# A change to a kernel

A Trainium2 kernel in Tile. Each change is traced through the code before it is run; then its result is given, and at the end why.

## The inputs

From the reference program:

~~~python
D_MODEL = 1024
BATCH = 1
SEQ = 512
DEPTH = 2
N_META = 16
CONV_GROUPS = 8
CONV_GROUP_DIM = 64
D_CONV = CONV_GROUPS * CONV_GROUP_DIM
CONV_WIDTH = 3
MLA_HEADS = 8
QK_NOPE = 64
QK_ROPE = 32
V_HEAD = 64
Q_LORA = 256
KV_LORA = 128
D_MLA = MLA_HEADS * V_HEAD
ROPE_BASE = 10000.0
Q_BLOCK = 128
NEG_INF = -1e30
D_FF = 2816
N_BRANCH = 2
ALPHA = (2 * DEPTH) ** 0.25
BETA = (8 * DEPTH) ** -0.25
LN_EPS = 1e-5
RMS_EPS = 1e-6
IN_SPLITS = (D_CONV, D_CONV, D_CONV, Q_LORA, KV_LORA, QK_ROPE, D_MODEL, D_MODEL)
D_IN = sum(IN_SPLITS)
kernel_name = 'hybrid_shortconv_mla_macaron_deepnorm'
_drawn_inputs = setup_inputs
def setup_inputs(seed: int = 0) -> dict:
    key = jax.random.key(seed)
    ks = jax.random.split(key, 18)
    L = DEPTH
    def dense(k, shape, scale=1.0):
        return jax.random.normal(k, shape, jnp.float32) * (scale * shape[-2] ** -0.5)
    def near_one(k, shape):
        return 1.0 + 0.02 * jax.random.normal(k, shape, jnp.float32)
    def small(k, shape):
        return 0.02 * jax.random.normal(k, shape, jnp.float32)
    return {
        'x': jax.random.normal(ks[0], (BATCH, SEQ, D_MODEL), jnp.float32),
        'meta_tokens': jax.random.normal(ks[1], (N_META, D_MODEL), jnp.float32),
        'ffn1_w_up': dense(ks[2], (L, D_MODEL, 2 * D_FF)),
        'ffn1_w_down': dense(ks[3], (L, D_FF, D_MODEL), BETA),
        'mix_w_in': dense(ks[4], (L, D_MODEL, D_IN)),
        'mix_b_gate': small(ks[5], (L, N_BRANCH, D_MODEL)),
        'conv_w': dense(ks[6], (L, CONV_WIDTH, D_CONV)),
        'q_norm_g': near_one(ks[7], (L, Q_LORA)),
        'w_uq': dense(ks[8], (L, Q_LORA, MLA_HEADS * (QK_NOPE + QK_ROPE))),
        'kv_norm_g': near_one(ks[9], (L, KV_LORA)),
        'w_ukv': dense(ks[10], (L, KV_LORA, MLA_HEADS * (QK_NOPE + V_HEAD))),
        'w_br_conv': dense(ks[11], (L, D_CONV, D_MODEL)),
        'w_br_mla': dense(ks[12], (L, D_MLA, D_MODEL)),
        'w_o': dense(ks[13], (L, D_MODEL, D_MODEL), BETA),
        'ffn2_w_up': dense(ks[14], (L, D_MODEL, 2 * D_FF)),
        'ffn2_w_down': dense(ks[15], (L, D_FF, D_MODEL), BETA),
        'ln_g': near_one(ks[16], (L, 3, D_MODEL)),
        'ln_b': small(ks[17], (L, 3, D_MODEL)),
    }
def setup_inputs(seed=0):
    import zlib
    import numpy as np
    out = dict(_drawn_inputs(seed))
    spreads = {}
    factors = {'meta_tokens': 2.675, 'mix_b_gate': 8.0, 'q_norm_g': 8.0, 'kv_norm_g': 8.0}
    for name, (base, spread) in spreads.items():
        noise = np.random.default_rng([zlib.crc32(name.encode()), seed]).standard_normal(out[name].shape)
        drawn = base * np.exp(spread * noise) if base else spread * noise
        out[name] = __import__('jax').numpy.asarray(drawn.astype(out[name].dtype))
    for name, factor in factors.items():
        out[name] = (out[name] * factor).astype(out[name].dtype)
    return out
~~~

## The kernel

This version passes the check below. Parts that the changes do not touch are left out, as marked.

~~~python
# ... lines 1 to 4 stand in the diff
from concourse import mybir
from concourse.masks import make_identity
from concourse._compat import with_exitstack
F32 = mybir.dt.float32
F32R = mybir.dt.float32r
BF16 = mybir.dt.bfloat16
I32 = mybir.dt.int32
AF = mybir.ActivationFunctionType
ALU = mybir.AluOpType
AX = mybir.AxisListType
P = 128
D = 1024
KD = D // P
KH = KD // 2
SEQ = 512
META = 16
T = SEQ + META
DEPTH = 2
D_FF = 2816
# ... lines 24 to 27 left out
ALPHA2 = 2.0 * (2 * DEPTH) ** 0.25
LN_EPS4 = 4.0 * 1e-5
RMS_EPS = 1e-6
# ... lines 31 to 41 stand in the diff
def trunk(ctx: ExitStack, tc: tile.TileContext, x, meta, f1_up, f1_dn, w_in, b_gate, conv_w, qn_g, w_uq,
          kvn_g, w_ukv, w_bc, w_bm, w_o, f2_up, f2_dn, ln_g, ln_b, rope, out):
    nc = tc.nc
    V, S, G, PE = nc.vector, nc.scalar, nc.gpsimd, nc.tensor
    const = ctx.enter_context(tc.tile_pool(name="const", bufs=1))
# ... lines 47 to 57 stand in the diff
        S.copy(hi, src)
        V.tensor_tensor(lo, src, hi.bitcast(F32), op=ALU.subtract)
    def mm3(ps, lhs, rhs, first, last, more=False):
        PE.matmul(ps, lhsT=lhs[0], rhs=rhs[0], start=first, stop=False, skip_group_check=more)
        PE.matmul(ps, lhsT=lhs[0], rhs=rhs[1], start=False, stop=False, skip_group_check=more)
        PE.matmul(ps, lhsT=lhs[1], rhs=rhs[0], start=False, stop=last, skip_group_check=more)
    def raw_tile(pool=rawp):
        return pool.tile([P, 1024], F32, name="raw")
# ... lines 66 to 68 left out
    def load(src, kc, cols, pool=rawp):
        raw = raw_tile(pool)[:, :kc * cols].rearrange("p (k c) -> p k c", c=cols)
        nc.sync.dma_start(raw, src.rearrange("(k p) c -> p k c", p=P))
        return raw
    def operand(raw, pool=wp):
# ... lines 74 to 81 stand in the diff
    make_identity(nc, idb)
    ones = const.tile([P, P], F32, name="ones")
    G.memset(ones, 1.0 / D)
    strip = const.tile([P, 256], BF16, name="strip")
    G.memset(strip, 0.0)
    G.affine_select(out=strip, in_=strip, pattern=[[1, 256]], compare_op=ALU.is_ge, fill=NEG, base=-P,
                    channel_multiplier=-1)
    strip2 = const.tile([P, 256], BF16, name="strip2")
    G.memset(strip2, 0.0)
    G.affine_select(out=strip2, in_=strip2, pattern=[[-1, 256]], compare_op=ALU.is_ge, fill=NEG, base=0,
                    channel_multiplier=1)
    lastm = const.tile([P, 16], BF16, name="lastm")
    G.memset(lastm, 0.0)
    G.affine_select(out=lastm, in_=lastm, pattern=[[1, 16]], compare_op=ALU.is_ge, fill=NEG, base=112,
                    channel_multiplier=-1)
    G.affine_select(out=lastm, in_=lastm, pattern=[[0, 16]], compare_op=ALU.is_ge, fill=NEG, base=-112,
# ... lines 98 to 150 stand in the diff
                PE.matmul(ps[0:n, at + 2 * i:at + 2 * i + 2], lhsT=a[:, i * n:(i + 1) * n], rhs=ones[:, 0:2],
                          start=j == 0, stop=j == len(parts) - 1)
        return ps[0:n, at:at + 2 * nt].rearrange("p (i c) -> p i c", c=2)[:, :, 0]
    def spread(c, n, nt, act, ps):
        ps = ps[:, :n * nt]
        for i in range(nt):
            dg = tmp(n)[0:n]
            if act:
                S.activation(dg, idf[0:n, 0:n], AF.Copy, scale=c[:, i:i + 1])
            else:
                V.tensor_scalar(dg, idf[0:n, 0:n], c[:, i:i + 1], None, op0=ALU.mult)
            PE.matmul(ps[:, i * n:(i + 1) * n], lhsT=ones[0:n, :], rhs=dg, start=True, stop=True)
        return ps
    def rsqrt(v, n, nt, by=float(D)):
        y, t, u = small(n, nt), small(n, nt), small(n, nt)
        V.tensor_scalar(y.bitcast(I32), v.bitcast(I32), 1, None, op0=ALU.logical_shift_right)
        V.tensor_scalar(y.bitcast(I32), y.bitcast(I32), -1.0, float(0x5f3759df), op0=ALU.mult, op1=ALU.add)
        V.tensor_tensor(t, y, y, op=ALU.mult)
        V.scalar_tensor_tensor(t, t, -0.5, v, op0=ALU.mult, op1=ALU.mult)
        V.scalar_tensor_tensor(y, t, 1.5, y, op0=ALU.add, op1=ALU.mult)
        V.tensor_tensor(t, y, y, op=ALU.mult)
        V.scalar_tensor_tensor(t, t, 0.375, v, op0=ALU.mult, op1=ALU.mult)
        V.scalar_tensor_tensor(u, t, -1.25, t, op0=ALU.add, op1=ALU.mult)
        V.tensor_scalar(u, u, by / 0.375, 1.875 * by, op0=ALU.mult, op1=ALU.add)
        V.tensor_tensor(y, u, y, op=ALU.mult)
        return y
    class Norm:
        def __init__(self, idx, pool):
            self.idx, self.pool, self.sums, self.y = idx, pool, {}, {}
        def shift_by(self, q0, w):
            ps = psum()[:, :w]
            PE.matmul(ps, lhsT=ones, rhs=r[:, 0, q0:q0 + w], start=True, stop=True)
            s = tmp(w)
            V.tensor_scalar(s, ps, float(KD), None, op0=ALU.mult)
            return s
        def add(self, m, q0, w):
            rm = r[:, m, q0:q0 + w]
            sq = tmp(w)
# ... lines 189 to 228 stand in the diff
        return rm
    def project(ps, u, nk, rhs, q0, w):
        for k in range(nk):
            mm3(ps, (u[0][:, k, :], u[1][:, k, :]), (rhs[0][:, k, q0:q0 + w], rhs[1][:, k, q0:q0 + w]),
                k == 0, k == nk - 1)
    def combos(hv, th, tl):
# ... lines 235 to 267 stand in the diff
        g1, u2, u1, g2 = [load(w_up[k * 512:(k + 1) * 512, c:c + 256], KH, 256, pool)
                          for k, c, pool in ((0, f * P, rawp), (1, D_FF + f * P, fp), (0, D_FF + f * P, rawp),
                                             (1, f * P, rawp))]
        x1a, x2a, x2b = [[t[:, k0:k0 + KH, q:q + w] for t in (xh, xl)] for k0, q in ((0, qa), (KH, qa), (KH, qb))]
        t1, t2, t3, nt4 = [[t[:, i, :, :w] for t in (th, tl)] for i in range(4)]
        def product(ps, u, xs, first):
            for j in range(2):
# ... lines 275 to 283 stand in the diff
        s1 = raw_tile(fp).rearrange("p (k c) -> p k c", c=256)
        V.tensor_tensor(s1, u1, u2, op=ALU.add)
        V.tensor_tensor(u1, g1, u1, op=ALU.subtract)
        V.tensor_tensor(g1, s1, g1, op=ALU.subtract)
# ... lines 288 to 295 stand in the diff
            S.activation(sg[j], pa[j], AF.Silu)
        product(pb, operand(u1), t3, False)
        for j in range(2):
            V.tensor_tensor(u3s[j], pb[j], m1[j], op=ALU.add)
# ... lines 300 to 311 stand in the diff
            S.activation(u2s[j], u2s[j], AF.Silu)
            V.tensor_tensor(u2s[j], u2s[j], u3s[j], op=ALU.mult)
            split(hh[:, qb:qb + w], hl[:, qb:qb + w], u2s[j])
        return hs
# ... lines 316 to 367 stand in the diff
            n = len(hs)
# ... lines 369 to 383 stand in the diff
                    G.tensor_tensor(rm, rm, shifts[part], op=ALU.subtract)
                else:
                    rm = r[:, m, q0:q0 + w]
# ... lines 387 to 404 stand in the diff
                if ci == 0 and mp == 0 and part == 0:
                    for i in range(4):
                        t0 = META + i * P
                        for half in range(2):
                            ps = psum2()
                            for kk in range(4):
                                k = half * 4 + kk
                                xf = tmp(P)
                                V.tensor_tensor(xf, xh[:, k, t0:t0 + P].bitcast(F32),
# ... lines 414 to 439 stand in the diff
                V.bn_aggr(mv, state[i])
                v, nb = small(P, 1), small(P, 1)
                V.tensor_scalar(v, mv[:, 1:2], LN_EPS4, None, op0=ALU.add)
                y = rsqrt(v, P, 1, 1.0)
                V.tensor_scalar(nb, mv[:, 0:1], y, -1.0, op0=ALU.mult, op1=ALU.mult)
                for c in range(2):
                    cs = slice(c * 512, (c + 1) * 512)
                    rc = rt[:, i, cs]
                    S.activation(rc, rc, AF.Identity, scale=y, bias=nb)
# ... lines 449 to 466 stand in the diff
            for q0, w in hv:
                ps = ps_of()[:, :w]
# ... lines 469 to 475 stand in the diff
        for d0, d1, s0 in ((0, 64, 0), (64, 80, 112), (80, 96, 96), (96, 128, 96)):
            split(ukr[0][:, :, d0:d1], ukr[1][:, :, d0:d1], raw[:, :, s0:s0 + d1 - d0])
# ... lines 478 to 501 stand in the diff
            for i in (1, 2):
                V.scalar_tensor_tensor(cs[:, s0:T], u[:, s0 + i:T + i], cw[i], cs[:, s0:T], op0=ALU.mult,
                                       op1=ALU.add)
# ... lines 505 to 510 left out
        kt = [[ap.tile([P, T], F32R, name=f"kt{i}{j}") for j in range(2)] for i in range(2)]
        zt = [ap.tile([P, 5, P], BF16, name="zt0")] * 2
        for i in range(2):
# ... lines 514 to 575 stand in the diff
    def heads_in(l, hv, wi, ap, ckn, cqn, kt, zt, ym, conv):
        qt = [[ap.tile([P, T], F32R, name=f"qt{i}{j}") for j in range(2)] for i in range(2)]
        for i in range(2):
# ... lines 579 to 711 left out
        for pr in range(4):
# ... lines 713 to 718 left out
                maxima(b)
            pys = [scores(b, vals, pr) for b in range(2)]
            normal(pr, pys)
# ... lines 722 to 728 stand in the diff
            tb = {}
            def hold(m, q0, w):
                tb[m, q0] = tmp(w)
                return tb[m, q0]
            gate(l, hv, wi, 1, m2, hold, psum)
            for i, (wbr, y) in enumerate(((w_bc, yc), (w_bm, ym))):
                ub = operand(load(wbr[l][:, m2 * P:(m2 + 2) * P], 4, 256))
                for j in range(2):
                    m = m2 + j
                    for q0, w in hv:
                        ps = psum()[:, :w]
                        project(ps, [t[:, :, j * P:(j + 1) * P] for t in ub], 4, y, q0, w)
                        th = r[:, m, q0:q0 + w] if i == 0 else tb[m, q0]
                        V.scalar_tensor_tensor(th, th, 1.0, ps, op0=ALU.add, op1=ALU.mult)
# ... lines 743 to 749 stand in the diff
            V.tensor_scalar(s, s, ALPHA2, None, op0=ALU.mult)
            for m in range(KD):
                if m:
                    rm = add_x(m, q0, w, G)
                V.scalar_tensor_tensor(rm, rm, ALPHA2, s, op0=ALU.mult, op1=ALU.subtract)
        def proj_o(m, u, q0, w):
            ps = psum()[:, :w]
            project(ps, u, KD, mg, q0, w)
# ... lines 758 to 790 stand in the diff
    f = np.float32
    inv = (f(1.0) / (f(10000.0) ** (np.arange(0, ROPE, 2, dtype=f) / f(ROPE)))).astype(f)
    ang = (np.arange(T, dtype=f)[:, None] * inv[None, :]).astype(f)
# ... lines 794 to 800 left out
    arrays, args = {}, []
# ... lines 802 to 810 left out
~~~

## The check

Each version is built for the chip and then run in the instruction-level simulator with its race detector on. The run must end, and the outputs must be finite and agree with the reference within bounds. A version can fail by a data race, a semaphore race, a deadlock, NaN or inf, wrong values, a read of memory that it has not written, or a refusal by the build. The simulator fills memory that was never written with NaN and refuses most reads of bytes that still belong to an earlier tile. Tile gives a tile its slot at its first write; tiles of one tag take their slots in the order in which the code first writes them, while other ready work may be reordered; a deadlock over slots is found when the kernel is built.

## Change 1, to the kernel above

~~~diff
--- before.py
+++ after.py
@@ -1,4 +1,4 @@
-from contextlib import ExitStack
+from contextlib import ExitStack, contextmanager
 import numpy as np
 import concourse.bass as bass
 import concourse.tile as tile
@@ -31,11 +31,10 @@
 NEG = -1e30
 SCALE = QKD ** -0.5
 FULL = ((0, 256), (256, 272))
-FULL2 = ((0, 272), (272, 256))
 TRIM = ((16, 256), (272, 256))
-EVEN = {FULL: ((0, 264), (264, 264)), FULL2: ((0, 264), (264, 264)), TRIM: TRIM}
-CHUNKS = ((0, 1), (1, 3), (3, 5), (5, 7), (7, 9), (9, 11))
-PLAIN = 2
+EVEN = {FULL: ((0, 264), (264, 264)), TRIM: TRIM}
+CHUNKS = ((0, 2), (2, 4), (4, 6), (6, 7), (7, 9), (9, 11))
+FFN_PS, MIX_PS = 4, 6
 KTILES = (0, 128, 256, 384, 400)
 C_B, C_C, C_H, C_CQ, C_KV, C_KR, C_GA, C_GB = 0, 512, 1024, 1536, 1792, 1920, 1952, 2976
 @with_exitstack
@@ -47,11 +46,19 @@
     tp = ctx.enter_context(tc.tile_pool(name="tmp", bufs=9))
     rawp = ctx.enter_context(tc.tile_pool(name="raw", bufs=4))
     wp = ctx.enter_context(tc.tile_pool(name="wp", bufs=4))
-    psp = ctx.enter_context(tc.tile_pool(name="psp", bufs=6, space=bass.MemoryType.PSUM))
+    banks = []
+    @contextmanager
+    def psum_split(n):
+        with tc.tile_pool(name="psp", bufs=1, space=bass.MemoryType.PSUM, reuse_waits="tile") as pool:
+            banks.append((pool, n))
+            yield
+            banks.pop()
     def psum():
-        return psp.tile([P, 512], F32, name="ps")
+        pool, n = banks[-1]
+        return pool.tile([P, 512], F32, name="ps", bufs=n)
     def psum2():
-        return psp.tile([P, 512], F32, name="pf", bufs=2)
+        pool, n = banks[-1]
+        return pool.tile([P, 512], F32, name="pf", bufs=8 - n)
     def tmp(w=272):
         return tp.tile([P, 272], F32, name="t")[:, :w]
     def split(hi, lo, src):
@@ -74,8 +81,8 @@
         u = unit(pool, raw.shape[1], raw.shape[2])
         split(*u, raw)
         return u
-    def columns(src, c):
-        return operand(load(src[:, c:c + P], KD, P))
+    def columns(src, c, pool=wp):
+        return operand(load(src[:, c:c + P], KD, P), pool)
     idf = const.tile([P, P], F32, name="idf")
     make_identity(nc, idf)
     idb = const.tile([P, P], BF16, name="idb")
@@ -98,53 +105,60 @@
                     channel_multiplier=1)
     cosT = const.tile([P, T], F32, name="cosT")
     sinT = const.tile([P, T], F32, name="sinT")
-    prm = const.tile([P, 208], F32, name="prm")
-    LG, LB, BG, QG, KG, CW, NG = 0, 48, 96, 128, 132, 134, 160
+    prm = const.tile([P, 160], F32, name="prm")
+    LG, LB, BG, QG, KG, CW = 0, 48, 96, 128, 132, 134
     def col(i):
         return prm[:, i:i + 1]
     xh = const.tile([P, KD, T], F32R, name="xh")
     xl = const.tile([P, KD, T], F32R, name="xl")
     r = const.tile([P, KD, T], F32, name="r")
-    with tc.tile_pool(name="xload", bufs=1, reuse_waits="tile") as xp:
+    def tokens_in(xt, c0):
+        for k in range(KD):
+            ps = psum()[:, :256]
+            for i in range(2):
+                PE.transpose(ps[:, i * P:(i + 1) * P], xt[i][:, k * P:(k + 1) * P], idf)
+            split(xh[:, k, c0:c0 + 256], xl[:, k, c0:c0 + 256], ps)
+            yield
+    def load_tokens(pool, i0):
+        xt = [raw_tile(pool) for _ in range(2)]
+        for i in range(2):
+            nc.sync.dma_start(xt[i], x[0, (i0 + i) * P:(i0 + i + 1) * P, :])
+        return xt
+    with tc.tile_pool(name="xload", bufs=1, reuse_waits="tile") as xp, psum_split(4):
         mt = xp.tile([META, D], F32, name="mt")
+        xt = load_tokens(rawp, 0)
         nc.sync.dma_start(mt, meta)
-        xt = [xp.tile([P, D], F32, name=f"xt{i}") for i in range(4)]
-        for i in range(4):
-            nc.sync.dma_start(xt[i], x[0, i * P:(i + 1) * P, :])
-        pa = xp.tile([P, P], F32, name="pa")
-        pb = xp.tile([32, P], F32, name="pb")
-        G.memset(pb, 0.0)
-        nc.scalar.dma_start(pa[0:48, :], ln_g.rearrange("l s (m p) -> (l s m) p", p=P))
-        nc.scalar.dma_start(pa[48:96, :], ln_b.rearrange("l s (m p) -> (l s m) p", p=P))
-        nc.scalar.dma_start(pa[96:128, :], b_gate.rearrange("l s (m p) -> (l s m) p", p=P))
-        nc.scalar.dma_start(pb[0:4, :], qn_g.rearrange("l (m p) -> (l m) p", p=P))
-        nc.scalar.dma_start(pb[4:6, :], kvn_g)
-        nc.scalar.dma_start(pb[6:30, :], conv_w.rearrange("l s (m p) -> (l s m) p", p=P))
-        nc.scalar.dma_start(cosT, rope[0])
-        nc.scalar.dma_start(sinT, rope[1])
+        for _ in tokens_in(xt, META):
+            pass
         pm = psum()
         for k in range(KD):
             PE.transpose(pm[:, k * META:(k + 1) * META], mt[:, k * P:(k + 1) * P], idf[0:META, 0:META])
-        pv = pm[:, 0:KD * META].rearrange("p (k c) -> p k c", c=META)
-        split(xh[:, :, 0:META], xl[:, :, 0:META], pv)
-        S.copy(r[:, :, 0:META], pv)
-        for h in range(2):
-            for k in range(KD):
-                ps = psum()[:, :256]
-                for i in range(2):
-                    PE.transpose(ps[:, i * P:(i + 1) * P], xt[2 * h + i][:, k * P:(k + 1) * P], idf)
-                c0 = META + h * 256
-                split(xh[:, k, c0:c0 + 256], xl[:, k, c0:c0 + 256], ps)
-                S.copy(r[:, k, c0:c0 + 256], ps)
+        split(xh[:, :, 0:META], xl[:, :, 0:META], pm[:, 0:KD * META].rearrange("p (k c) -> p k c", c=META))
+    def rest_in(pool):
+        xt = load_tokens(pool, 2)
+        pa, pb = tmp(P), tmp(P)[0:32]
+        G.memset(pb, 0.0)
+        for dst, src in ((pa[0:48], ln_g.rearrange("l s (m p) -> (l s m) p", p=P)),
+                         (pa[48:96], ln_b.rearrange("l s (m p) -> (l s m) p", p=P)),
+                         (pa[96:128], b_gate.rearrange("l s (m p) -> (l s m) p", p=P)),
+                         (pb[0:4], qn_g.rearrange("l (m p) -> (l m) p", p=P)), (pb[4:6], kvn_g),
+                         (pb[6:30], conv_w.rearrange("l s (m p) -> (l s m) p", p=P)),
+                         (cosT, rope[0]), (sinT, rope[1])):
+            nc.gpsimd.dma_start(dst, src)
+        yield
+        yield from tokens_in(xt, META + 256)
         ps = psum()
         PE.transpose(ps[:, 0:P], pa, idf)
         PE.transpose(ps[:, P:P + 32], pb, idf[0:32, 0:32])
         V.tensor_copy(prm[:, 0:160], ps[:, 0:160])
         V.tensor_scalar(prm[:, BG:BG + 32], prm[:, BG:BG + 32], 0.5, None, op0=ALU.mult)
-        V.tensor_scalar(prm[:, NG:NG + 48], prm[:, LG:LG + 48], -1.0, None, op0=ALU.mult)
-    TOKENS = {256: (128, 2), 264: (88, 3), 272: (68, 4)}
+        for m in range(KD):
+            V.tensor_tensor(r[:, m, :], xh[:, m, :].bitcast(F32), xl[:, m, :].bitcast(F32), op=ALU.add)
+            if m % 4 == 3:
+                yield
+    TOKENS = {256: (128, 2), 272: (68, 4)}
     def small(n, nt):
-        return tp.tile([P, 4], F32, name="sm", bufs=8)[0:n, 0:nt]
+        return tp.tile([P, 8], F32, name="sm", bufs=8)[0:n, 0:nt]
     def token_sums(ps, at, parts, n, nt):
         for i in range(nt):
             for j, a in enumerate(parts):
@@ -189,40 +203,47 @@
             S.activation(sq, rm, AF.Square)
             if m == 0:
                 self.sums[q0] = (rm, sq)
-            elif m < KD - 1:
+            else:
                 s, q = self.sums[q0]
-                s2, q2 = s, q
                 if m == 1:
-                    s2, q2 = [self.pool.tile([P, 272], F32, name=n, bufs=1)[:, :w] for n in ("rs", "rq")]
-                    self.sums[q0] = (s2, q2)
+                    self.sums[q0] = [self.pool.tile([P, 272], F32, name=n, bufs=1)[:, :w] for n in ("rs", "rq")]
+                s2, q2 = self.sums[q0]
                 V.tensor_tensor(s2, s, rm, op=ALU.add)
                 G.tensor_tensor(q2, q, sq, op=ALU.add)
-            else:
-                s, q = self.sums[q0]
-                n, nt = TOKENS[w]
-                ps = psum()
-                mean = token_sums(ps, 0, (s, rm), n, nt)
-                ex2 = token_sums(ps, 2 * nt, (q, sq), n, nt)
-                mu, v, my = small(n, nt), small(n, nt), small(n, nt)
-                V.tensor_copy(mu, mean)
-                V.tensor_tensor(v, mu, mu, op=ALU.mult)
-                V.scalar_tensor_tensor(v, ex2, LN_EPS4, v, op0=ALU.add, op1=ALU.subtract)
-                y = rsqrt(v, n, nt)
-                V.tensor_tensor(my, mu, y, op=ALU.mult)
-                self.y[q0] = y, my
-        def spread(self, q0, w):
+        def run(self, q0, w):
+            idx = self.idx
             n, nt = TOKENS[w]
-            y, my = self.y[q0]
-            self.y[q0] = spread(y, n, nt, False, psum2()), spread(my, n, nt, True, psum2())
-        def finish(self, m, q0, w):
-            idx = self.idx
-            y, my = self.y[q0]
-            rm = r[:, m, q0:q0 + w]
-            bt = tmp(w)
-            S.activation(bt, my, AF.Identity, scale=col(NG + idx * KD + m), bias=col(LB + idx * KD + m))
-            V.scalar_tensor_tensor(rm, rm, col(LG + idx * KD + m), y, op0=ALU.mult, op1=ALU.mult)
-            V.tensor_tensor(rm, rm, bt, op=ALU.add)
-            split(xh[:, m, q0:q0 + w], xl[:, m, q0:q0 + w], rm)
+            s, q = self.sums[q0]
+            ps = psum2()
+            mean = token_sums(ps, 0, (s,), n, nt)
+            ex2 = token_sums(ps, 2 * nt, (q,), n, nt)
+            mu, mud, v = small(n, nt), small(n, nt), small(n, nt)
+            V.tensor_copy(mu, mean)
+            V.tensor_scalar(mud, mean, float(D), None, op0=ALU.mult)
+            V.tensor_tensor(v, mu, mu, op=ALU.mult)
+            V.scalar_tensor_tensor(v, ex2, LN_EPS4, v, op0=ALU.add, op1=ALU.subtract)
+            y = rsqrt(v, n, nt)
+            yield
+            mean = tmp(w)
+            S.copy(mean, spread(mud, n, nt, True, psum2()))
+            for m in range(KD):
+                rm = r[:, m, q0:q0 + w]
+                G.tensor_tensor(rm, rm, mean, op=ALU.subtract)
+            yield
+            y = spread(y, n, nt, False, psum2())
+            yield
+            for m in range(KD):
+                rm = r[:, m, q0:q0 + w]
+                hi, lo = [t[:, m, q0:q0 + w] for t in (xh, xl)]
+                g, b = [col(i + idx * KD + m) for i in (LG, LB)]
+                V.scalar_tensor_tensor(rm, rm, g, y, op0=ALU.mult, op1=ALU.mult)
+                if idx % 3:
+                    S.activation(rm, rm, AF.Identity, bias=b)
+                    split(hi, lo, rm)
+                else:
+                    S.activation(hi, rm, AF.Identity, bias=b)
+                    V.scalar_tensor_tensor(lo, rm, b, hi.bitcast(F32), op0=ALU.add, op1=ALU.subtract)
+                yield
     def add_x(m, q0, w, eng):
         rm = r[:, m, q0:q0 + w]
         eng.tensor_tensor(rm, xh[:, m, q0:q0 + w].bitcast(F32), xl[:, m, q0:q0 + w].bitcast(F32), op=ALU.add)
@@ -235,33 +256,52 @@
         (qa, w), (qb, _) = hv
         for k in range(KH):
             a1, b1, a2, b2 = [r[:, m, q:q + w] for m in (k, KH + k) for q in (qa, qb)]
-            G.tensor_tensor(a1, b1, a1, op=ALU.subtract)
-            G.tensor_tensor(b1, b2, b1, op=ALU.subtract)
-            G.tensor_tensor(b2, b2, a1, op=ALU.subtract)
-            G.tensor_tensor(a2, a2, b2, op=ALU.subtract)
-            for i, t in enumerate((a1, b2, b1, a2)):
+            t1, t2, t3, nt4 = [tmp(w) for _ in range(4)]
+            for i, (t, x1, x2) in enumerate(((t1, b1, a1), (t2, b2, t1), (t3, b2, b1), (nt4, a2, t2))):
+                G.tensor_tensor(t, x1, x2, op=ALU.subtract)
                 split(th[:, i, k, :w], tl[:, i, k, :w], t)
-    def up_plain(hp, fp, w_up, f, hv, mid, pending):
-        o = []
-        for c in (f * P, D_FF + f * P):
-            o.append([operand(load(w_up[k * 512:(k + 1) * 512, c:c + 256], KH, 256)) for k in range(2)])
-        hs = [[hp.tile([P, T], F32R, name=n) for n in ("hh", "hl")] for _ in range(2)]
+    def up_start(hp, dp, w_up, hv, pending, th, tl):
+        def half(i, p, pool):
+            c = i * D_FF + 2 * p * P
+            return [operand(load(w_up[k * 512:(k + 1) * 512, c:c + 256], KH, 256), pool) for k in range(2)]
+        def product(o, j, q0, w):
+            ps = psum()[:, :w]
+            for k in range(KD):
+                mm3(ps, [t[:, k % KH, j * P:(j + 1) * P] for t in o[k // KH]], [t[:, k, q0:q0 + w] for t in (xh, xl)],
+                    k == 0, k == KD - 1)
+            return ps
+        hs = [[hp.tile([P, T], F32R, name=n) for n in ("hh", "hl")] for _ in range(4)]
+        def silu(o, j, m, q0, w):
+            ps = product(o, j, q0, w)
+            sg[m, q0] = tmp(w)
+            S.activation(sg[m, q0], ps, AF.Silu)
+        def times(o, j, m, q0, w):
+            ps = product(o, j, q0, w)
+            hh, hl = [t[:, q0:q0 + w] for t in hs[m]]
+            t = sg.pop((m, q0))
+            V.tensor_tensor(t, t, ps, op=ALU.mult)
+            split(hh, hl, t)
+        sg = {}
+        def step(part):
+            if part == 0:
+                next(pending, None)
+        g0, u0, g1 = half(0, 0, wp), half(1, 0, wp), half(0, 1, dp)
+        for part, (q0, w) in enumerate(hv):
+            for j in range(2):
+                silu(g0, j, j, q0, w)
+                step(part)
+                times(u0, j, j, q0, w)
+                step(part)
+            if part == 0:
+                for _ in pending:
+                    pass
+            for j in range(2):
+                silu(g1, j, 2 + j, q0, w)
+        combos(EVEN[hv], th, tl)
+        u1 = half(1, 1, wp)
         for q0, w in hv:
-            for j, (hh, hl) in enumerate(hs):
-                p = [psum()[:, :w] for _ in range(2)]
-                for i in range(2):
-                    for k in range(KD):
-                        mm3(p[i], [t[:, k % KH, j * P:(j + 1) * P] for t in o[i][k // KH]],
-                            [t[:, k, q0:q0 + w] for t in (xh, xl)], k == 0, k == KD - 1)
-                sg = tmp(w)
-                S.activation(sg, p[0], AF.Silu)
-                V.tensor_tensor(sg, sg, p[1], op=ALU.mult)
-                split(hh[:, q0:q0 + w], hl[:, q0:q0 + w], sg)
-            if pending:
-                pending()
-                pending = None
-        for step in mid:
-            step()
+            for j in range(2):
+                times(u1, j, 2 + j, q0, w)
         return hs
     def up_seven(hp, fp, w_up, f, hv, mid, th, tl):
         (qa, w), (qb, _) = hv
@@ -275,9 +315,11 @@
                 for k in range(KH):
                     mm3(ps[j], [t[:, k, j * P:(j + 1) * P] for t in u], [t[:, k, :] for t in xs],
                         first and k == 0, k == KH - 1, not first)
-        pa, pb, pc = [[psum()[:, :w] for _ in range(2)] for _ in range(3)]
+        def pair():
+            return [psum()[:, :w] for _ in range(2)]
         hs = [[hp.tile([P, T], F32R, name=n) for n in ("hh", "hl")] for _ in range(2)]
         m1, u2s, u3s, sg = [[tmp(w) for _ in range(2)] for _ in range(4)]
+        pa, pb = pair(), pair()
         product(pa, operand(g1), x1a, True)
         for j in range(2):
             S.copy(m1[j], pa[j])
@@ -288,8 +330,9 @@
         product(pb, operand(g1), t2, True)
         for j in range(2):
             V.tensor_tensor(u2s[j], pb[j], m1[j], op=ALU.add)
-        product(pc, operand(s1), t1, True)
         mid[0]()
+        if mid[2]:
+            mid[1]()
         product(pa, operand(g2), x2a, False)
         V.tensor_tensor(g2, g2, g1, op=ALU.subtract)
         for j in range(2):
@@ -300,12 +343,22 @@
         product(pb, operand(u2), nt4, False)
         for j in range(2):
             hh, hl = hs[j]
-            V.tensor_tensor(u3s[j], pc[j], u3s[j], op=ALU.add)
             V.tensor_tensor(m1[j], pb[j], m1[j], op=ALU.add)
             V.tensor_tensor(sg[j], sg[j], m1[j], op=ALU.mult)
             split(hh[:, qa:qa + w], hl[:, qa:qa + w], sg[j])
-        mid[1]()
+        if mid[2]:
+            mid[2](hs)
+        pc = pair()
+        product(pc, operand(s1), t1, True)
+        if mid[2]:
+            mid[3]()
+        for j in range(2):
+            V.tensor_tensor(u3s[j], pc[j], u3s[j], op=ALU.add)
+        if not mid[2]:
+            mid[1]()
         product(pc, operand(g2), x2b, False)
+        if mid[2]:
+            mid[3]()
         for j in range(2):
             hh, hl = hs[j]
             V.tensor_tensor(u2s[j], pc[j], u2s[j], op=ALU.add)
@@ -316,52 +369,54 @@
     def ffn(l, w_up, w_dn, idx, hv, pending, tail=None):
         with tc.tile_pool(name="ffn_t", bufs=1, reuse_waits="tile") as ttp, \
                 tc.tile_pool(name="ffn_h", bufs=8, reuse_waits="tile") as hp, \
-                tc.tile_pool(name="ffn_w", bufs=2, reuse_waits="tile") as dp:
+                tc.tile_pool(name="ffn_w", bufs=2, reuse_waits="tile") as dp, psum_split(FFN_PS):
             th, tl = [ttp.tile([P, 4, KH, 264], F32R, name=n) for n in ("th", "tl")]
             norm = Norm(idx, dp)
-            down = tail(dp, ttp) if tail else down_features(hv, norm)
-            def unit_down(ci, hs, mp, pool, parts):
-                f0, n = 2 * CHUNKS[ci][0], len(hs)
-                u = operand(load(w_dn[f0 * P:(f0 + n) * P, mp * 256:(mp + 1) * 256], n, 256), pool)
-                return lambda part: down(ci, hs, mp, u, part)
-            prev = None
-            for ci, (p0, p1) in enumerate(CHUNKS):
-                hs = []
-                todo = []
-                if prev:
-                    todo = [(ci - 1, prev, mp) for mp in range(4)]
-                n = p1 - p0
+            down = tail(dp) if tail else down_features(hv, norm)
+            def weights(ci, mp, pool):
+                f0, f1 = [2 * c for c in CHUNKS[ci]]
+                return load(w_dn[f0 * P:f1 * P, mp * 256:(mp + 1) * 256], f1 - f0, 256, pool)
+            def by_tile(u, n):
+                return [[t[:, k, :] for t in u] for k in range(n)]
+            def steps(ci, hs, mps):
+                def step(_=None):
+                    for mp in mps:
+                        u = by_tile(operand(weights(ci, mp, rawp), dp), len(hs))
+                        for part in range(2):
+                            down(ci, hs, mp, u, part)
+                return step
+            def last_units():
+                for mp in range(4):
+                    raw = weights(last, mp, dp)
+                    if mp < 2:
+                        ds.append(by_tile(operand(raw, dp), 4))
+                    else:
+                        ds.append([])
+                        for k in range(0, 4, 2):
+                            u = [hp.tile([P, T], F32R, name=n)[:, :512].rearrange("p (k c) -> p k c", c=256)
+                                 for n in ("hh", "hl")]
+                            split(*u, raw[:, k:k + 2, :])
+                            ds[mp] += by_tile(u, 2)
+            def down_last(hs, part):
+                for mp in range(4):
+                    down(last, hs, mp, ds[mp], part)
+            def early(now):
+                last_units()
+                down_last(ready + now, 0)
+            ds, last = [], len(CHUNKS) - 1
+            hs = up_start(hp, dp, w_up, hv, pending if l or idx else pending(dp), th, tl)
+            prev = hs
+            for ci, (p0, p1) in enumerate(CHUNKS[1:], 1):
+                ready = []
                 for p in range(p0, p1):
-                    now, todo = todo[:4 // n], todo[4 // n:]
-                    def run(a):
-                        def step():
-                            for args in a:
-                                d = unit_down(*args, dp, None)
-                                for part in range(2):
-                                    d(part)
-                        return step
-                    mid = [run(now[:1]), run(now[1:])]
-                    if p < PLAIN:
-                        hs += up_plain(hp, dp, w_up, 2 * p, hv, mid, pending if p == 0 else None)
-                        if p == 0:
-                            combos(EVEN[hv], th, tl)
-                    else:
-                        hs += up_seven(hp, dp, w_up, 2 * p, EVEN[hv], mid, th, tl)
-                prev = hs
-            tail_units = down.last(ttp)
-            ds = []
-            n = len(prev)
-            f0 = 2 * CHUNKS[-1][0]
-            for mp in range(4):
-                u = [t[:, mp, :n] for t in tail_units]
-                split(*u, load(w_dn[f0 * P:, mp * 256:(mp + 1) * 256], n, 256, dp))
-                ds.append(u)
-            for part in range(2 if not tail else 4):
-                for mp, u in enumerate(ds):
-                    down(len(CHUNKS) - 1, prev, mp, u, part)
-                    if part == 1 and mp == 0 and not tail:
-                        norm.spread(*hv[0])
-            return down.end
+                    mps = ((0, 1), (2, 3)) if p1 - p0 == 1 else ((0,), (1,)) if p == p0 else ((2,), (3,))
+                    mid = [steps(ci - 1, prev, mp) for mp in mps] + ([early, down.step] if p == 10 else [None])
+                    ready += up_seven(hp, dp, w_up, 2 * p, EVEN[hv], mid, th, tl)
+                prev = ready
+            if tail:
+                down.close()
+            down_last(prev, 1)
+            return down.end()
     def down_features(hv, norm):
         def down(ci, hs, mp, u, part):
             q0, w = hv[part]
@@ -369,15 +424,12 @@
             for j in range(2):
                 m = 2 * mp + j
                 final = ci == len(CHUNKS) - 1
-                if final and part == 1 and mp:
-                    for i in range(8 * (2 * mp - 2 + j) // 6, 8 * (2 * mp - 1 + j) // 6):
-                        norm.finish(i, *hv[0])
                 ps = psum()[:, :w] if final else psum2()[:, :w]
                 for k in range(n):
-                    mm3(ps, [t[:, k, j * P:(j + 1) * P] for t in u], [t[:, q0:q0 + w] for t in hs[k]],
+                    mm3(ps, [t[:, j * P:(j + 1) * P] for t in u[k]], [t[:, q0:q0 + w] for t in hs[k]],
                         k == 0, k == n - 1)
                 if ci == 0:
-                    rm = add_x(m, q0, w, V)
+                    rm = r[:, m, q0:q0 + w]
                     V.scalar_tensor_tensor(rm, rm, ALPHA2, ps, op0=ALU.mult, op1=ALU.add)
                     if m == 0:
                         shifts[part] = norm.shift_by(q0, w)
@@ -387,18 +439,24 @@
                     V.tensor_tensor(rm, rm, ps, op=ALU.add)
                 if final:
                     norm.add(m, q0, w)
-        def last(ttp):
-            return [ttp.tile([P, 4, 4, 256], F32R, name=n) for n in ("th", "tl")]
+                    if part:
+                        if m:
+                            step()
+                        if m > 5:
+                            step()
+        def step():
+            if "run" not in state:
+                state["run"] = norm.run(*hv[0])
+            next(state["run"], None)
         def end():
-            norm.spread(*hv[1])
-            for m in range(KD):
-                norm.finish(m, *hv[1])
+            return norm.run(*hv[1])
+        state = {}
         shifts = {}
-        down.last, down.end = last, end
+        down.step, down.end = step, end
         return down
     def down_tokens(l):
         rt = r.rearrange("p k t -> p (k t)")[:, 0:4 * D].rearrange("p (i d) -> p i d", d=D)
-        def make(dp, ttp):
+        def make(dp):
             state = {}
             def down(ci, hs, mp, u, part):
                 last = ci == len(CHUNKS) - 1
@@ -414,26 +472,27 @@
                                                 xl[:, k, t0:t0 + P].bitcast(F32), op=ALU.add)
                                 PE.transpose(ps[:, kk * P:(kk + 1) * P], xf, idf)
                             S.activation(rt[:, i, half * 512:(half + 1) * 512], ps, AF.Copy, scale=ALPHA2)
-                for i in ((part,) if last else (2 * part, 2 * part + 1)):
+                for i in (2 * part, 2 * part + 1):
                     ps = psum()[:, :256] if last else psum2()[:, :256]
                     t0 = META + i * P
                     n = len(hs)
                     for k in range(n):
-                        mm3(ps, [t[:, t0:t0 + P] for t in hs[k]], [t[:, k, :] for t in u], k == 0, k == n - 1)
+                        mm3(ps, [t[:, t0:t0 + P] for t in hs[k]], u[k], k == 0, k == n - 1)
                     rm = rt[:, i, mp * 256:(mp + 1) * 256]
                     V.tensor_tensor(rm, rm, ps, op=ALU.add)
                     if last and mp % 2:
                         c = mp // 2
                         if c == 0:
-                            state[i] = dp.tile([P, 2, 6], F32, name="st", bufs=2)
+                            state[i] = dp.tile([P, 2, 6], F32, name="st", bufs=4)
                         V.bn_stats(state[i][:, c, :], rt[:, i, c * 512:(c + 1) * 512])
-                        if c == 1:
+                        if c == 1 and part:
                             end(i)
-            def last(ttp):
-                gb = state["gb"] = [dp.tile([P, D], F32, name=n) for n in ("wh", "wl")]
+            def close():
+                gb = state["gb"] = [wp.tile([P, D], F32R, name=n).bitcast(F32) for n in ("wh", "wl")]
                 for t, p in zip(gb, (ln_g, ln_b)):
                     nc.gpsimd.dma_start(t, p[l, 2:3, :].partition_broadcast(P))
-                return [ttp.tile([P, 4, 4, 256], F32R, name=n) for n in ("th", "tl")]
+                for i in range(2):
+                    end(i)
             def end(i):
                 gb = state["gb"]
                 mv = dp.tile([P, 2], F32, name="mv", bufs=2)
@@ -449,18 +508,18 @@
                     V.tensor_tensor(rc, rc, gb[0][:, cs], op=ALU.mult)
                     V.tensor_tensor(rc, rc, gb[1][:, cs], op=ALU.add)
                     nc.sync.dma_start(out[0, i * P:(i + 1) * P, cs], rc)
-            down.last, down.end = last, lambda: None
+            down.close, down.step, down.end = close, lambda: None, lambda: None
             return down
         return make
     def mixer(l, hv, pending):
         wi = w_in[l]
-        with tc.tile_pool(name="mix_y", bufs=1, reuse_waits="tile") as yp:
+        with tc.tile_pool(name="mix_y", bufs=1, reuse_waits="tile") as yp, psum_split(MIX_PS):
             yc = [yp.tile([P, 4, T], F32R, name=f"yc{i}") for i in range(2)]
             ym = [yp.tile([P, 4, T], F32R, name=f"ym{i}") for i in range(2)]
             with tc.tile_pool(name="att", bufs=1, reuse_waits="tile") as ap:
                 attention(l, hv, wi, ap, yc, ym, pending)
             with tc.tile_pool(name="mrg", bufs=1, reuse_waits="tile") as mp_:
-                return merge(l, hv, wi, mp_, yc, ym)
+                return merge(l, hv, wi, yp, mp_, yc, ym)
     def gate(l, hv, wi, i, m2, dst, ps_of):
         for j in range(2):
             u = columns(wi, (C_GA, C_GB)[i] + (m2 + j) * P)
@@ -469,7 +528,6 @@
                 project(ps, u, KD, (xh, xl), q0, w)
                 S.activation(dst(m2 + j, q0, w), ps, AF.Tanh, bias=col(BG + (l * 2 + i) * KD + m2 + j), scale=0.5)
     def attention(l, hv, wi, ap, yc, ym, pending):
-        kv = FULL2 if hv is TRIM else hv
         ukv = columns(wi, C_KV)
         raw = load(wi[:, C_KR - 96:C_KR + 32], KD, P)
         ukr = unit()
@@ -478,24 +536,28 @@
         ckn = [ap.tile([P, T], F32R, name=f"ckn{i}") for i in range(2)]
         cqn = [ap.tile([P, 2, T], F32R, name=f"cqn{i}") for i in range(2)]
         cs_of = {}
-        def conv_c(j):
-            cs = cs_of[j] = ap.tile([P, T], F32, name="cs", bufs=1)
-            uc = columns(wi, C_C + j * P)
-            for q0, w in FULL:
-                ps = psum2()[:, :w]
-                project(ps, uc, KD, (xh, xl), q0, w)
-                S.copy(cs[:, q0:q0 + w], ps)
-        def conv_h(j):
+        def conv_c(j, uc, part):
+            if part == 0:
+                cs_of[j] = [ap.tile([P, T + 2], F32, name=n, bufs=1) for n in ("cs", "u")]
+            q0, w = FULL[part]
+            ps = psum2()[:, :w]
+            project(ps, uc, KD, (xh, xl), q0, w)
+            S.copy(cs_of[j][0][:, q0:q0 + w], ps)
+        def conv_h(j, uh, part):
+            cs, u = cs_of[j]
+            q0, w = FULL[part]
+            if part == 0:
+                G.memset(u[:, 0:2], 0.0)
+            ps = psum2()[:, :w]
+            project(ps, uh, KD, (xh, xl), q0, w)
+            V.tensor_tensor(u[:, 2 + q0:2 + q0 + w], cs[:, q0:q0 + w], ps, op=ALU.mult)
+        def conv(j):
             if j:
-                conv_c(j)
-            cs = cs_of[j]
-            u = ap.tile([P, T + 2], F32, name="u", bufs=1)
-            G.memset(u[:, 0:2], 0.0)
-            uh = columns(wi, C_H + j * P)
-            for q0, w in FULL:
-                ps = psum2()[:, :w]
-                project(ps, uh, KD, (xh, xl), q0, w)
-                V.tensor_tensor(u[:, 2 + q0:2 + q0 + w], cs[:, q0:q0 + w], ps, op=ALU.mult)
+                for step, c in ((conv_c, C_C), (conv_h, C_H)):
+                    uu = columns(wi, c + j * P)
+                    for part in range(2):
+                        step(j, uu, part)
+            cs, u = cs_of[j]
             s0 = hv[0][0]
             cw = [col(CW + (l * 3 + i) * 4 + j) for i in range(3)]
             S.activation(cs[:, s0:T], u[:, s0:T], AF.Copy, scale=cw[0])
@@ -514,62 +576,72 @@
             G.memset(zt[i], 0.0)
             G.memset(kt[i][0][96:97, :].bitcast(F32), -1.0)
             G.memset(kt[i][1][96:97, :].bitcast(F32), 0.0)
-        with tc.tile_pool(name="low", bufs=1, reuse_waits="tile") as lp:
+        with tc.tile_pool(name="low", bufs=1, reuse_waits="tile") as lp, \
+                tc.tile_pool(name="low_w", bufs=2, reuse_waits="tile") as lwp:
             ckv, krot = [lp.tile([P, T], F32, name=n) for n in ("ckv", "krot")]
             cq = [lp.tile([P, T], F32, name=f"cq{i}") for i in range(2)]
             ucq = [columns(wi, C_CQ + j * P) for j in range(2)]
             def first(part):
-                q0, w = kv[part]
+                q0, w = FULL[part]
                 n, nt = TOKENS[w]
                 ps = psum()[:, :w]
                 project(ps, ukv, KD, (xh, xl), q0, w)
                 S.copy(ckv[:, q0:q0 + w], ps)
                 sk = tmp(w)
                 S.activation(sk, ps, AF.Square)
+                step(part)
                 ps = psum()[:, :w]
                 project(ps, ukr, KD, (xh, xl), q0, w)
+                step(part)
                 a, b = tmp(w), tmp(w)
                 V.tensor_tensor(a[64:96], ps[96:128], cosT[96:128, q0:q0 + w], op=ALU.mult)
                 V.tensor_tensor(b[64:96], ps[64:96], sinT[64:96, q0:q0 + w], op=ALU.mult)
                 V.tensor_tensor(krot[64:96, q0:q0 + w], a[64:96], b[64:96], op=ALU.add)
-                p0, w0 = hv[part]
                 sq = []
                 for j in range(2):
-                    ps = psum()[:, :w0]
-                    project(ps, ucq[j], KD, (xh, xl), p0, w0)
-                    S.copy(cq[j][:, p0:p0 + w0], ps)
-                    t = tmp(w0)
+                    ps = psum()[:, :w]
+                    project(ps, ucq[j], KD, (xh, xl), q0, w)
+                    S.copy(cq[j][:, q0:q0 + w], ps)
+                    t = tmp(w)
                     S.activation(t, ps, AF.Square)
                     sq.append(t)
+                for _ in range(KD + 1):
+                    step(part)
                 return sk, sq
+            def step(part):
+                if part == 0:
+                    next(pending, None)
             def second(part, sk, sq):
-                res = []
-                for parts, mul, (q0, w) in (((sk,), 8.0, kv[part]), (sq, 4.0, hv[part])):
-                    n, nt = TOKENS[w]
-                    ms = token_sums(psum(), 0, parts, n, nt)
-                    v = small(n, nt)
-                    V.tensor_scalar(v, ms, mul, RMS_EPS, op0=ALU.mult, op1=ALU.add)
-                    res.append((rsqrt(v, n, nt), n, nt))
-                return res
+                n, nt = TOKENS[FULL[part][1]]
+                v = small(n, 2 * nt)
+                for i, (parts, mul) in enumerate((((sk,), 8.0), (sq, 4.0))):
+                    V.tensor_scalar(v[:, i * nt:(i + 1) * nt], token_sums(psum(), 0, parts, n, nt), mul, RMS_EPS,
+                                    op0=ALU.mult, op1=ALU.add)
+                return rsqrt(v, n, 2 * nt)
             def third(part, res):
-                for i, (q0, w) in enumerate((kv[part], hv[part])):
-                    y = spread(*res[i], False, psum())
-                    for c, gi, hi, lo in (((ckv, KG + l, ckn[0], ckn[1]),) if i == 0 else
-                                          [(cq[j], QG + 2 * l + j, cqn[0][:, j], cqn[1][:, j]) for j in range(2)]):
+                q0, w = FULL[part]
+                n, nt = TOKENS[w]
+                for i, of in enumerate((((ckv, KG + l, ckn[0], ckn[1]),),
+                                        [(cq[j], QG + 2 * l + j, cqn[0][:, j], cqn[1][:, j]) for j in range(2)])):
+                    y = spread(res[:, i * nt:(i + 1) * nt], n, nt, False, psum())
+                    for c, gi, hi, lo in of:
                         c = c[:, q0:q0 + w]
                         V.scalar_tensor_tensor(c, c, col(gi), y, op0=ALU.mult, op1=ALU.mult)
                         split(hi[:, q0:q0 + w], lo[:, q0:q0 + w], c)
             sums = first(0)
-            pending()
+            uc, uh = [columns(wi, c, lwp) for c in (C_C, C_H)]
+            conv_c(0, uc, 0)
+            conv_h(0, uh, 0)
             res = second(0, *sums)
             sums = first(1)
             third(0, res)
             res = second(1, *sums)
-            conv_c(0)
+            conv_c(0, uc, 1)
+            conv_h(0, uh, 1)
             third(1, res)
             for i in range(2):
                 split(kt[i][0][64:96, :], kt[i][1][64:96, :], krot[64:96, :])
-        heads(l, hv, wi, ckn, cqn, kt, zt, ym, conv_h)
+        heads(l, hv, wi, ckn, cqn, kt, zt, ym, conv)
     def heads(l, hv, wi, *args):
         with tc.tile_pool(name="hds", bufs=1, reuse_waits="tile") as ap:
             heads_in(l, hv, wi, ap, *args)
@@ -722,7 +794,7 @@
             gate_a(2 * pr)
             if pr < 3:
                 conv(pr + 1)
-    def merge(l, hv, wi, mp_, yc, ym):
+    def merge(l, hv, wi, yp, mp_, yc, ym):
         mg = [mp_.tile([P, KD, T], F32R, name=f"mg{i}") for i in range(2)]
         norm = Norm(l * 3 + 1, mp_)
         for m2 in range(0, KD, 2):
@@ -743,7 +815,6 @@
                         if i == 1:
                             V.tensor_tensor(th, th, r[:, m, q0:q0 + w], op=ALU.add)
                             split(mg[0][:, m, q0:q0 + w], mg[1][:, m, q0:q0 + w], th)
-        hv = FULL2 if hv is FULL else hv
         for q0, w in hv:
             rm = add_x(0, q0, w, G)
             s = norm.shift_by(q0, w)
@@ -758,33 +829,31 @@
             rm = r[:, m, q0:q0 + w]
             V.tensor_tensor(rm, rm, ps, op=ALU.add)
             norm.add(m, q0, w)
-        held = []
+        units = []
         for m in range(KD):
-            u = columns(w_o[l], m * P)
+            raw = load(w_o[l][:, m * P:(m + 1) * P], KD, P)
+            if m < 4:
+                u = operand(raw)
+            else:
+                t = yp.tile([P, 4, T], F32R, name=("yc0", "yc1", "ym0", "ym1")[m - 4]).rearrange("p a b -> p (a b)")
+                u = [t[:, i * D:(i + 1) * D].rearrange("p (k c) -> p k c", c=P) for i in range(2)]
+                split(*u, raw)
+            units.append(u)
             proj_o(m, u, *hv[0])
-            if m < 5:
-                proj_o(m, u, *hv[1])
-            else:
-                held.append((m, u))
-        todo = list(range(KD))
-        for m, u in held:
-            proj_o(m, u, *hv[1])
-            if m == 5:
-                norm.spread(*hv[0])
-            for _ in range(3 if m > 5 else 2):
-                norm.finish(todo.pop(0), *hv[0])
-        def end():
-            norm.spread(*hv[1])
-            for m in range(KD):
-                norm.finish(m, *hv[1])
-        return end
-    pending = None
+        run = None
+        for m in range(KD):
+            proj_o(m, units[m], *hv[1])
+            run = run or norm.run(*hv[0])
+            for _ in range((1, 1, 0, 2, 2, 2, 2, 1)[m]):
+                next(run, None)
+        return norm.run(*hv[1])
+    pending = rest_in
     for l in range(DEPTH):
         last = l == DEPTH - 1
         hv = TRIM if last else FULL
-        pending = ffn(l, f1_up[l], f1_dn[l], l * 3, FULL2 if l else FULL, pending)
+        pending = ffn(l, f1_up[l], f1_dn[l], l * 3, FULL, pending)
         pending = mixer(l, hv, pending)
-        pending = ffn(l, f2_up[l], f2_dn[l], l * 3 + 2, TRIM if last else FULL2, pending, down_tokens(l) if last else None)
+        pending = ffn(l, f2_up[l], f2_dn[l], l * 3 + 2, hv, pending, down_tokens(l) if last else None)
 _INS = ['x', 'meta_tokens', 'ffn1_w_up', 'ffn1_w_down', 'mix_w_in', 'mix_b_gate', 'conv_w', 'q_norm_g', 'w_uq',
         'kv_norm_g', 'w_ukv', 'w_br_conv', 'w_br_mla', 'w_o', 'ffn2_w_up', 'ffn2_w_down', 'ln_g', 'ln_b']
 def _rope_rows():
~~~

### Trace

1. The hunks, in order.
 - Imports and constants: `CHUNKS` starts with `(0, 2)`, `FULL2` and `PLAIN` go, `FFN_PS, MIX_PS = 4, 6`.
 - PSUM: one pool of tags "ps" (6) and "pf" (2) becomes a pool per phase, "ps" with `bufs=n` and "pf" with `bufs=8 - n`.
 - `columns` takes a pool; `prm` shrinks to 160; half the token loading moves into the generator `rest_in`; "sm" widens to 8 columns.
 - `Norm`: `add` only accumulates `rs`/`rq`; `run` is a generator that forms sums, rsqrt and output.
 - `combos` uses four "t" tiles; `up_plain` becomes `up_start`.
 - `up_seven`: `pc` is made late and `mid` may hold four entries.
 - `ffn`: chunk 0 is `up_start`, the rest `up_seven`, with `early` and `last_units` for the last weights.
 - `down_features`, `down_tokens`: new stepping, `close`, and `st` with four slots.
 - `mixer`, `attention`, `merge`: the conv in parts, `pending` stepped, `w_o` units kept in tags of `yp`.
 - Driver: `pending` is a generator, first `rest_in`.

2. PSUM space. A tile is [P, 512] F32, which is 2 KiB, one bank. In an FFN phase "ps" has 4 and "pf" 8 − 4 = 4; in the mixer 6 and 2. Both total 8, the bank count the Trainium skill's PSUM page gives. It fits.

3. `prm`. Does anything still read columns 160 and up? `NG` is gone with `finish`. `LG, LB, BG, QG, KG, CW` end at 134 + 24 = 158, inside the 160 that `V.tensor_copy(prm[:, 0:160], ps[:, 0:160])` writes. Closed.

4. Startup. Does `up_start` read `xh` before it is written? Part 0 reads columns 0 to 256; `tokens_in(xt, META)` wrote 16 to 272 and the meta split 0 to 16. Before part 1, `for _ in pending: pass` drains `rest_in`, which writes 272 to 528 and all of `r`. `combos` reads `r` only after that. Every byte has a writer.

5. `combos` signs. Formerly a1 = b1−a1, b1 = b2−b1, b2 = b2−a1, a2 = a2−b2, stored as (a1, b2, b1, a2). Now t1 = b1−a1, t2 = b2−t1, t3 = b2−b1, nt4 = a2−t2, stored in that order. The values match, and `r` stays intact, so `rm = r[:, m, q0:q0 + w]` at `ci == 0` replaces `add_x` correctly. "t" use: four held `sg` plus four is 8 of 9.

6. "hh"/"hl" slots, 8 each. Chunks use 4, 4, 4, 2, 4, 4 tiles, and `last_units` 2 more of each. Chunk 2 takes chunk 0's slots, last read in chunk 1. The `last_units` tiles follow chunk 4's last reads, since at p = 10 `mid[0]` and `mid[1]` run before `mid[2]`. Part 0 of the early down reads columns 0 to 256, and p = 10 has by then written 0 to 264. Closed.

7. `up_seven` at its first trip, p = 2, chunk 1 with `prev` from chunk 0. `pa, pb = pair(), pair()` take four "ps" tiles, all the FFN pool has. In code order: `S.copy(m1[j], pa[j])`, product into `pb`, `V.tensor_tensor(u2s[j], pb[j], m1[j], ...)`, then `mid[0]()`.
 Does `mid[0]` need a "ps" tile? It is `steps(0, prev, (0,))`, which calls `down(0, hs, 0, u, 0)`. The product there takes `psum2()`, since `final` is false. At m = 0, however, `shifts[part] = norm.shift_by(q0, w)` runs, and `shift_by`, which is unchanged, begins `ps = psum()[:, :w]`. That is a fifth "ps" tile.

8. What frees a bank for it? `pa` is read last by `S.activation(sg[j], pa[j], AF.Silu)`, after `product(pa, operand(g2), x2a, False)`. `pb` is read last by `V.tensor_tensor(m1[j], pb[j], m1[j], ...)`, after the `u3s` add. All of this stands after `mid[0]()` in the code, but none of it reads a result of `mid[0]`. Could other ready work simply run ahead and free `pa`? The product can. The silu, though, is the first write of `sg[0]`, a tile of tag "t" from `tmp(w)`.

9. The order inside "t". First writes in code order at p = 2: `m1[0]`, `m1[1]`, `u2s[0]`, `u2s[1]`, then `s` of `shift_by` (`V.tensor_scalar(s, ps, float(KD), ...)`) for part 0, then `s` for part 1, then `sg[0]`, `sg[1]`, `u3s[0]`, `u3s[1]`. Tiles of one tag are first written in code order, so `sg[0]` cannot be written before `s`, even with "t" slots free.
 The circle: `s` reads the `shift_by` bank; its matmul needs a "ps" slot; `pa[0]` gives one up only after the silu into `sg[0]`; `sg[0]` comes after `s`. The `pb` way is no better, since `u3s` also follows `s`.

10. Does some line break it? The old kernel held six banks and ran chunk 0's m = 0 down inside `up_plain`, after its products were consumed. Here `banks[-1]` is the FFN pool with n = 4, and no "ps" tile other than `pa` and `pb` is live to be released. Nothing else writes `sg` earlier: `m1, u2s, u3s, sg` are only named up front, and a tile gets its slot at its first write. The circle stands, in the very first `ffn`.

11. `Norm.run` for `hv[1]`. `return down.end()` hands back an unstarted generator, so `rs`/`rq` of pool `dp` (or `mp_`) are read by `token_sums` after their pool has closed. In the FFN after `merge`, `g1`'s unit in `dp` is written before that read in code order. Whether the tile's release still covers such a late reader is not shown, so this stays a possible second fault.

12. Last `ffn`. `close` sets `gb` before any `end(i)`, `st` has 4 slots for four token tiles, and `end(2)` and `end(3)` come with part 1. In `early` the 4 `dp` "raw" tiles share 2 slots with `u2` and `s1`; `operand(s1)` uses `wp` and does not wait on `early`, so those slots free.

13. Weighing. The circle of step 9 needs no timing: it holds on every schedule that keeps the order within a tag, and it is met when the slots are assigned, before any value is computed. The closed-pool read of step 11 is uncertain and comes later. The forecast is a deadlock over the "ps" and "t" slots, found at the build.

Verdict before the run: it deadlocks (chance of passing: 12 in 100).

### Result

The version deadlocked.

~~~text
DeadlockException: Deadlock detected!
Tile ps_918 (needed by I-919, InstMatmult from kernel.py::196) is waiting for a slot of tag 'ps' (without tag= or offset=, a tile's tag is its name) of pool 'psp' (bufs=4); all of that tag's slots are held by ps_830, ps_831, ps_832, ps_833.
Tile raw_1594 (needed by I-1595, InstDMACopy from kernel.py::78) is waiting for a slot of tag 'raw' (without tag= or offset=, a tile's tag is its name) of pool 'ffn_w' (bufs=2); all of that tag's slots are held by raw_1207, raw_1259.
Tile wh_1263 (needed by I-1265, InstTensorCopy from kernel.py::65) is waiting for a slot of tag 'wh' (without tag= or offset=, a tile's tag is its name) of pool 'wp' (bufs=4); all of that tag's slots are held by wh_1033, wh_1071, wh_1167, wh_1229.
Tile raw_1596 (needed by I-1597, InstDMACopy from kernel.py::78) is waiting for a slot of tag 'raw' (without tag= or offset=, a tile's tag is its name) of pool 'raw' (bufs=4); all of that tag's slots are held by raw_1205, raw_1209, raw_1211, raw_1592.
If the tiles on a line above must be live at the same time, raise bufs= for their tag or give some of them another tag.
  line 876, in kernel: with tile.TileContext(nc) as tc:
~~~

## Trying a fix

Steps 7 to 9 found this fault. ps_918 is the fifth "ps" tile of step 7, asked for by the matmul in shift_by; ps_830 to ps_833 are pa and pb, filling bufs=4. The waits for raw_1594, raw_1596 and wh_1263 are likely work stuck behind it. Taking the bank from "pf" cuts the circle.

~~~diff
--- before.py
+++ after.py
@@ -193,5 +193,5 @@
             self.idx, self.pool, self.sums, self.y = idx, pool, {}, {}
         def shift_by(self, q0, w):
-            ps = psum()[:, :w]
+            ps = psum2()[:, :w]
             PE.matmul(ps, lhsT=ones, rhs=r[:, 0, q0:q0 + w], start=True, stop=True)
             s = tmp(w)
~~~

"pf" has 4 slots in an FFN and 2 in the mixer, and no tile of it waits on pa or pb, so s and then sg can be written. At p = 2 the two shifts plus m1, u2s, u3s and sg make ten "t" tiles for nine slots. The downs of p = 3 need no "t" tile and can free the shifts ahead. That reordering and the late read of rs and rq after their pool closes are the risks. Chance of passing: 62 in 100.

The patched version passed the check.

The pass confirms that moving `shift_by` to "pf" frees the build of its circle, and that neither the ten "t" tiles nor the late read of `rs` and `rq` fails the check; it was not run on a chip. The patch cures the fault. It gives up a "pf" slot for each shift while its bank is read, in `merge` too, where "pf" has 2 and no wait was reported. No other place is shown to need mending.

## Why change 1 failed

The deciding rule is the check's: tiles of one tag are first written in code order, so the silu, the last reader of `pa[0]`, cannot write `sg[0]` before `s` is written. The message does not list "t"; that link comes from the code. The old kernel was protected by running these steps at the end of `up_plain`, after its products were consumed; its six "ps" banks would have left none spare at `mid[0]()` in `up_seven`.

On a chip. The build stops while the instructions are being ordered, so no program exists and nothing reaches a chip.

The trace in hindsight. The cause was reached. Steps 7 to 9 decided it.

Step 6 is false in "`last_units` 2 more of each": for `mp` 2 and 3, `range(0, 4, 2)` gives two rounds each, so 4 of "hh" and 4 of "hl". With chunk 5's four of each that makes 8, filled once chunk 4's four are released, so its conclusion stands.

Step 11 left the late read of `rs`/`rq` after pool close open. The patched version keeps `return down.end()` and that read, so the check accepts it. The other recounted numbers hold, 158 of `prm` and 8 of 9 "t" tiles among them.

To carry over. When a change cuts the slots of a tag, or moves a callback so that it runs between the writing of tiles and their last readers, count the callback's own tiles of that tag against the slots left, and check whether a scratch tile it takes from a shared tag must be first written before the scratch tiles those last readers write.
